# A change to a kernel

A Trainium2 kernel in raw Bass. Each change is traced through the code before it is run; then its result is given, and at the end why.

## The inputs

From the reference program:

~~~python
D_MODEL = 2048
BATCH = 1
SEQ = 256
DEPTH = 1
CTX_LEN = 256
GRID_W = 64
N_DIR = 2
D_MIX = D_MODEL
SSD_WIDTH = D_MIX // 2
GDN_WIDTH = D_MIX - SSD_WIDTH
SSD_HEAD_DIM = 64
SSD_HEADS = SSD_WIDTH // SSD_HEAD_DIM
SSD_GROUPS = 2
SSD_HEADS_PER_GROUP = SSD_HEADS // SSD_GROUPS
SSD_STATE = 128
SSD_CONV_DIM = SSD_WIDTH + 2 * SSD_GROUPS * SSD_STATE
GDN_HEAD_DIM = 128
GDN_HEADS = GDN_WIDTH // GDN_HEAD_DIM
GDN_CONV_DIM = 3 * GDN_WIDTH
CONV_K = 5
CHUNK = 128
EPS = 1e-6
OFF_XBC = D_MIX
OFF_DT = OFF_XBC + SSD_CONV_DIM
OFF_QKV = OFF_DT + N_DIR * SSD_HEADS
OFF_BETA = OFF_QKV + GDN_CONV_DIM
OFF_ALPHA = OFF_BETA + N_DIR * GDN_HEADS
IN_DIM = OFF_ALPHA + N_DIR * GDN_HEADS
DEPTH_2 = 2
ATTN_WIDTH = D_MODEL // 2
CONV_WIDTH = D_MODEL - ATTN_WIDTH
N_HEADS = 8
HEAD_DV = ATTN_WIDTH // N_HEADS
HEAD_DK = HEAD_DV // 2
N_CONV_GROUPS = 8
CONV_K_2 = 3
D_FF = 4 * D_MODEL
NUM_BUCKETS = 32
MAX_DISTANCE = 128
MAX_EXACT = NUM_BUCKETS // 2
Q_BLOCK = 128
NEG = -1e30
def setup_inputs(seed=0):
    out = dict(first_inputs(seed))
    for name, value in second_inputs(seed + 1).items():
        if name != "x":
            out[name + "_2"] = value
    return out
def setup_inputs(seed=0):
    import zlib
    import numpy as np
    out = dict(_drawn_inputs(seed))
    spreads = {}
    factors = {'conv_ssd_b': 4.064,
     'ssd_d': 2.739,
     'gdn_norm_w': 3.864,
     'q_norm_g_2': 7.083,
     'k_norm_g_2': 5.802,
     'lambda_q1_2': 2.673,
     'subln_g_2': 4.763}
    for name, (base, spread) in spreads.items():
        noise = np.random.default_rng([zlib.crc32(name.encode()), seed]).standard_normal(out[name].shape)
        drawn = base * np.exp(spread * noise) if base else spread * noise
        out[name] = jnp.asarray(drawn.astype(out[name].dtype))
    for name, factor in factors.items():
        out[name] = (out[name] * factor).astype(out[name].dtype)
    return out
~~~

## The kernel

This version passes the check below. Parts that the changes do not touch are left out, as marked.

~~~python
import math
import numpy as np
import concourse.bass as bass
from concourse import mybir
from contextlib import ExitStack
F32 = mybir.dt.float32
F32R = mybir.dt.float32r
ACT = mybir.ActivationFunctionType
ALU = mybir.AluOpType
AX = mybir.AxisListType
ds = bass.ds
P = 128
D = 2048
KT = D // P
L = 256
T = 512
C = T // P
ROW = 64
HG = 8
# ... lines 20 to 25 stand in the diff
DK = 64
BUCKETS = 32
# ... lines 28 to 35 stand in the diff
U_WOUT = U_SSD + 2 * TS
# ... lines 37 to 46 stand in the diff
N_CONST = KEEP + (6 + 2 * LEVELS) * P
DIST = 384
# ... lines 49 to 69 left out
    def put(name, k, a):
        at = CONST[name] + k * P
        out[:, at:at + P] = a
# ... lines 73 to 90 left out
def bucket_rows():
# ... lines 92 to 96 left out
    large = exact + (ratio * np.float32(BUCKETS - exact)).astype(np.int32)
# ... lines 98 to 103 stand in the diff
        self.n = c + i * (4 * groups)
        self.raw = c % RAW
        self.turn = c // RAW + i * groups
        self.slot = c % SPL
        self.bank = c % 2
    def ahead(self, k):
        return Unit(self.c + k, self.i, self.groups)
class Chain:
    def __init__(self, eng, sem):
        self.eng, self.sem, self.base, self.n = eng, sem, 0, 0
    def begin(self, i, per, start=0):
        self.before, self.per = self.base + self.n, per
        self.base, self.n = i * per + (self.before - start * per), 0
    def end(self, turns):
        assert self.n == self.per, f"{self.n} counted instructions in a turn, not {self.per}"
        self.base, self.n = self.before + turns * self.per, 0
    def add(self, instruction):
        instruction.then_inc(self.sem, 1)
        self.n += 1
    def wait(self):
        self.eng.wait_ge(self.sem, self.base + self.n)
    def link(self, instruction):
        self.add(instruction)
        self.wait()
def build(nc, stream, x_dram, const_dram, bucket_dram, par_dram, rel_dram, out_dram, scratch):
    ctx = ExitStack()
    with ctx:
        def sem(name):
            return ctx.enter_context(nc.semaphore(name))
        arena = ctx.enter_context(nc.sbuf_tensor("arena", [P, 53200], F32))
        top = {"at": 0}
        def put(name, cols, dt=F32, at=None):
            if at is None:
                at = top["at"]
                top["at"] = at + 4 * cols
            assert at + 4 * cols <= 4 * 53200, (name, at + 4 * cols - 4 * 53200)
            assert at % 32 == 0, (name, at)
            return nc.alloc_sbuf_tensor_at(name, [P, cols], dt, offset=ARENA0 + at)
        ARENA0 = nc.sbuf_base - 4 * 53200
        raw = [put(f"raw{r}", D) for r in range(RAW)]
        w_hi = [put(f"w_hi{s}", D, F32R) for s in range(SPL)]
        w_lo = [put(f"w_lo{s}", D, F32R) for s in range(SPL)]
        a_hi = put("a_hi", KT * T, F32R)
        a_lo = put("a_lo", KT * T, F32R)
        X_RES = top["at"]
# ... lines 149 to 151 left out
        by_dist = put("by_dist", DIST, at=4 * (RAW * D + 2 * SPL * D + 2 * KT * T + 16 + DIST))
        keep = put("keep", KEEP)
# ... lines 154 to 159 stand in the diff
        wk_s = put("wk_s", TS * 80)
        scans = top["at"]
        xr = put("xr", KT * T)
# ... lines 163 to 175 stand in the diff
        top["at"] = scans
        g_pad = [put(f"g_pad{j}", w) for j, w in enumerate((272, 528, 528))]
        g_acc = [put(f"g_acc{j}", w, at=X_RES + 4 * a) for j, (w, a) in enumerate(((264, 0), (520, 264), (520, 784)))]
# ... lines 179 to 204 left out
        s_C = put("s_C", 8 * P)
# ... lines 206 to 211 stand in the diff
        h_lo = put("h_lo", KT * L, F32R)
        mo = put("mo", KT * L, at=shared + 4 * KT * L)
        bias = put("bias", 2 * HEADS * L, at=4 * (RAW * D + 2 * SPL * D + KT * L))
# ... lines 215 to 232 left out
        psum = [ctx.enter_context(nc.psum_tensor(f"bank{k}", [P, 512], F32)) for k in range(8)]
        def K(name, k=0, w=P):
            at = CONST[name] + k * P
            return keep[:, at:at + w] if at < KEEP else masks[:, at - KEEP:at - KEEP + w]
        def par(name, k=0, w=1):
            at = PAR[name][0]
            return pars[:, ds(at + k, w)] if not isinstance(k, int) else pars[:, at + k:at + k + w]
# ... lines 240 to 247 stand in the diff
            vn_mm vn_ready s_mm s_ready o_mm osq_ready oss o_rs head_done bc_pad bc_conv bc_ready b_turned
# ... lines 249 to 254 left out
        S = {n: sem(n) for n in names}
        def split_act(act, u):
            act.wait_ge(raw_ready[u.raw], (u.turn + 1) * 16)
            if u.c >= SPL:
                act.wait_ge(unit_done, u.n - SPL + 1)
            act.copy(w_hi[u.slot][:], raw[u.raw][:]).then_inc(hi_ready, 1)
# ... lines 261 to 277 stand in the diff
            acc = psum[u.bank][:, 0:n]
            first, final = (order[0], order[-1]) if order else (0, KT - 1)
            for k in order or range(*part):
                if comes and k in comes[1]:
                    pe.wait_ge(comes[0], comes[1][k])
                wh, wl = (w[u.slot][:, k * P:(k + 1) * P] for w in (w_hi, w_lo))
                pe.matmul(acc, wh, lo[:, k, 0:n], start=(k == first), stop=False)
                pe.matmul(acc, wl, hi[:, k, 0:n], start=False, stop=False)
                last = pe.matmul(acc, wh, hi[:, k, 0:n], start=False, stop=(k == final))
            if part[1] == KT:
                last.then_inc(unit_done, 1)
        u_hi3, u_lo3 = (a[:].rearrange("p (k t) -> p k t", t=T) for a in (a_hi, a_lo))
        y_hi3, y_lo3 = (a[:, 0:KT * L].rearrange("p (k t) -> p k t", t=L) for a in (a_hi, a_lo))
        h_hi3, h_lo3 = (a[:].rearrange("p (k t) -> p k t", t=L) for a in (h_hi, h_lo))
        def leave(eng, k):
            eng.drain().then_inc(S["left"], 1)
            eng.wait_ge(S["left"], 4 * k)
        def d3(ap, n):
            return ap.rearrange("p (a b) -> p a b", b=n)
# ... lines 297 to 302 left out
        def bc(ap2, n):
            return ap2.unsqueeze(2).broadcast_to([P, ap2.shape[1], n])
# ... lines 305 to 307 left out
        def tiles(eng, g, per, body, own=None):
            if g == 0:
                with eng.Fori(0, 2) as i:
                    if own:
                        own.begin(i, per)
                    for t in range(2):
                        body(i, t, True)
                if own:
                    own.end(2)
            else:
                for t in range(4, TS):
                    body(0, t, t + 1 < TS)
# ... lines 320 to 330 left out
        def _(sp):
# ... lines 332 to 349 stand in the diff
                sp.dma_start(out_dram[q * 512:(q + 1) * 512, :].rearrange("(k p) t -> p k t", p=P),
                             d3(x_res[:, q * 4 * L:(q + 1) * 4 * L], L)).then_inc(S["out_done"], 16)
            sp.wait_ge(S["out_done"], 64)
            sp.wait_ge(S["rel_out"], 32)
        @block.gpsimd
        def _(pool):
            own = Chain(pool, S["pool_own"])
# ... lines 357 to 383 stand in the diff
            with pool.Fori(0, HG) as i:
                pool.wait_ge(S["s_ready"], i * 6 + 1)
                pool.tensor_copy(g_w[:], wk_g[:, ds(i * 48, 48)]).then_inc(S["gw_ready"], 1)
                pool.wait_ge(S["l_ready"], i + 1)
                for level in range(LEVELS):
# ... lines 389 to 392 left out
                    for d in range(2):
                        m = pool.tensor_tensor(d3(g_M[level % 2][:, d * 512:d * 512 + 512], P),
# ... lines 395 to 408 stand in the diff
            for e in range(1 + 2 * LAYERS):
# ... lines 410 to 414 left out
                src, ready, at = (mo, S["mo_ready"], 0) if e == 0 else (x_res, S["sx_upd"], (e - 1) * KT)
# ... lines 416 to 435 left out
        def _(pe):
# ... lines 437 to 447 left out
            pe.wait_ge(S["ld_par"], 32)
# ... lines 449 to 486 stand in the diff
                        unit_mm(pe, Unit(U_GDN + 4 + j, i), u_hi3, u_lo3, T if j in (1, 2) else L, part=(k0, k1))
# ... lines 488 to 531 left out
                for step in range(4):
# ... lines 533 to 549 left out
                    for d in range(2):
# ... lines 551 to 554 left out
                        if step < 3:
                            mm(psum[2 + d][:, 0:P], g_ke[:, b * P:(b + 1) * P], v, start=True, stop=True).then_inc(S["s_mm"], 1)
                        if step >= 2:
                            a = d * 2 + c
                            m = mm(psum[4][:, c * P:(c + 1) * P], v, g_A[:, a * P:(a + 1) * P],
                                   start=False, stop=(step == 3), skip_group_check=True)
                m.then_inc(S["o_mm"], 1)
# ... lines 562 to 573 stand in the diff
            unit_mm(pe, Unit(U_SSD + 1), u_hi3, u_lo3, L)
# ... lines 575 to 581 left out
            for g in range(2):
                def tile(i, t, more):
# ... lines 584 to 598 left out
# ... lines 599 to 604 stand in the diff
                        for c in range(2):
                            o = psum[7][e * 64:e * 64 + 64, c * P:(c + 1) * P]
                            for d in range(2):
# ... lines 608 to 611 left out
                                m = mm(o, s_H[:, s:s + 64], s_C[:, b * P:(b + 1) * P], start=False, stop=(d == 1),
                                       skip_group_check=True)
                    m.then_inc(S["y_mm"], 1)
                tiles(pe, g, 0, tile)
                pe.wait_ge(S["grp_sq"], g + 1)
# ... lines 617 to 623 stand in the diff
            pe.wait_ge(S["turned_ready"], 16)
            for k in range(8):
                if k >= 6:
                    pe.wait_ge(S["flip_read"], k - 5)
                mm(psum[2 + k % 6][:], K("flip"), turned[:, k * 512:(k + 1) * 512], start=True, stop=True).then_inc(S["flip_mm"], 1)
# ... lines 629 to 707 left out
        def _(act):
            own = Chain(act, S["act_own"])
            f = act.activation
            def root(out, in_, tmp, scale, last, bias=None):
                own.link(f(tmp, in_, ACT.Ln, bias=EPS_C, scale=scale))
# ... lines 713 to 761 stand in the diff
                bank = psum[v.bank]
                m = act.copy(rows4(g_pad[j][:, 2:PADW]), d3(bank[:, 0:L], ROW))
                if j:
                    m = act.copy(g_pad[j][:, PADW:PADW + L], bank[:, L:T])
                m.then_inc(S["pad_ready"], 1)
                split_act(act, v.ahead(2))
# ... lines 768 to 774 left out
            def head(i, more):
# ... lines 776 to 819 left out
                f(g_X[:, 0:L], psum[4][:, 0:L], ACT.Square).then_inc(S["osq_ready"], 1)
# ... lines 821 to 828 stand in the diff
            act.preload_act_table_set(LOG_EXP)
            with act.Fori(0, HG - 1) as i:
                own.begin(i, 3)
# ... lines 832 to 838 stand in the diff
                act.wait_ge(unit_done, u.n + 1)
# ... lines 840 to 873 left out
            for g in range(2):
                def tile(i, t, more):
# ... lines 876 to 878 left out
                    f(s_C[:, T:2 * T], psum[4][:], ACT.Exp).then_inc(S["s_exp"], 1)
# ... lines 880 to 883 left out
# ... lines 884 to 890 stand in the diff
            act.dma_start(d3(x_res[:], L), x_dram[:, 0:L].rearrange("(k p) t -> p k t", p=P)).then_inc(S["x_loaded"], 16)
            def projected4(i):
                for j in range(4):
                    u = Unit(U_WOUT + j, i)
                    act.wait_ge(unit_done, u.n + 1)
                    act.copy(mo[:, ds(i * (4 * L) + j * L, L)], psum[u.bank][:, 0:L]).then_inc(S["mo_ready"], 1)
# ... lines 897 to 921 left out
            for l in range(LAYERS):
# ... lines 923 to 987 left out
                for kind, q in MLP_ORDER:
                    def turn_(i, j):
                        u = Unit(c + j, i)
                        if kind == "up":
                            at = (l * FQ + q) * KT + j + 1
                            act.wait_ge(unit_done, u.n + 1)
                            f(hbuf[:, (j % 2) * L:(j % 2) * L + L], psum[u.bank][:, 0:L], ACT.Relu).then_inc(S["relu_ready"], 1)
                            split_act(act, u.ahead(2))
# ... lines 996 to 1004 stand in the diff
            own = Chain(dve, S["dve_own"])
            tt, ts, stt = dve.tensor_tensor, dve.tensor_scalar, dve.scalar_tensor_tensor
            def conv(pad, acc, n, weight):
                own.link(ts(acc[:, 0:n], pad[:, 0:n], weight(0), None, ALU.mult))
                for k in range(1, TAPS):
                    m = stt(acc[:, 0:n], pad[:, k:k + n], weight(k), acc[:, 0:n], ALU.mult, ALU.add)
# ... lines 1011 to 1042 stand in the diff
            dve.wait_ge(S["sm_soft"], 1)
# ... lines 1044 to 1049 stand in the diff
                b = d3(psum[3][:, d * 192:d * 192 + 192], 48)
                dve.tensor_copy(cum3[:, :, d * 16:d * 16 + 16], b[:, :, d * 16:d * 16 + 16])
# ... lines 1052 to 1057 stand in the diff
                return wk_g[:].rearrange("p (h k d c) -> p h k d c", k=6, d=2, c=C)[:, :, kind]
# ... lines 1059 to 1064 left out
            for d in range(2):
# ... lines 1066 to 1068 left out
                tt(head_cols(3)[:, :, d], by_head(tm3[:, :, 64:80])[:, :, d], by_head(exp3[:, :, 32:48])[:, :, d], ALU.mult)
# ... lines 1070 to 1090 stand in the diff
                for d in range(2):
# ... lines 1092 to 1150 left out
                dve.wait_ge(S["o_rs"], i + 1)
# ... lines 1152 to 1166 stand in the diff
                dve.wait_ge(S["bc_pad"], j + 1)
                if j:
                    dve.wait_ge(S["bc_ready"], j)
                conv(s_pad, s_acc, 520 if j < 2 else 262,
                     lambda k: par("conv_ssd", (8 + j) * TAPS + k)).then_inc(S["bc_conv"], 1)
            def conv_tile(i, t):
# ... lines 1173 to 1178 stand in the diff
            for g in range(2):
                def tile(i, t, more):
# ... lines 1181 to 1191 left out
# ... lines 1192 to 1197 stand in the diff
                    for d in range(2):
# ... lines 1199 to 1221 left out
                    dve.wait_ge(S["y_mm"], i * 2 + (t + 1))
# ... lines 1223 to 1234 stand in the diff
                tt(a_lo[:, x], x_res[:, x], a_hi[:, x], ALU.subtract).then_inc(S["y_ready"], 1)
            lam = d3(par("lam", 0, LAYERS * 4 * DK), DK)
            own.link(tt(d3(b_s[:, 0:4 * DK], DK), lam[:, 0:8:2], lam[:, 1:8:2], ALU.mult))
            dve.tensor_reduce(small[:, 16:20], d3(b_s[:, 0:4 * DK], DK), AX.X, ALU.add).then_inc(S["lam_d"], 1)
# ... lines 1239 to 1265 left out
                def low(g):
                    dve.wait_ge(S["h_hi_ready"], e * 8 + g + 1)
                    tt(h_lo[:, g * T:(g + 1) * T], hbuf[:, (g % 2) * T:(g % 2) * T + T], h_hi[:, g * T:(g + 1) * T],
                       ALU.subtract).then_inc(S["h_ready2"], 1)
# ... lines 1270 to 1279 left out
            for l in range(LAYERS):
# ... lines 1281 to 1345 left out
                def add_to_x(i, c, j, signal):
                    u = Unit(c + j, i)
                    dve.wait_ge(unit_done, u.n + 1)
                    x = x_res[:, ds(i * (4 * L) + j * L, L)]
# ... lines 1350 to 1356 stand in the diff
# ... lines 1357 to 1360 left out
                for kind, q in MLP_ORDER:
                    def turn_(i, j):
                        if kind == "up":
# ... lines 1364 to 1367 left out
                            tt(a_lo[:, tile], hbuf[:, (2 + j % 2) * L:(3 + j % 2) * L], a_hi[:, tile], ALU.subtract
# ... lines 1369 to 1375 stand in the diff
def run(eng, turn, last):
    with eng.Fori(0, 3 if last else 4) as i:
        for j in range(4):
            turn(i, j)
    if last:
        for j in range(4):
            turn(3, j)
# ... lines 1383 to 1385 left out
def kernel(**inputs):
# ... lines 1387 to 1397 left out
    z, x, bc = columns(w_in[:, 0:2048]), columns(w_in[:, xbc:xbc + 1024]), columns(w_in[:, xbc + 1024:dt])
# ... lines 1399 to 1413 left out
    stream = np.concatenate(parts)
# ... lines 1415 to 1418 left out
    def par(name, v):
        at, w = PAR[name]
        assert v.shape == (P, w), (name, v.shape)
        pars[:, at:at + w] = v
# ... lines 1423 to 1456 left out
    scratch = [nc.dram_tensor("by_distance", (2 * HEADS, DIST), F32, kind="Internal").ap(),
               nc.dram_tensor("bias_table", (P, 2 * HEADS * L), F32, kind="Internal").ap()]
# ... lines 1459 to 1461 left out
~~~

## The check

Each version is built for the chip and then run in the instruction-level simulator with its race detector on. The run must end, and the outputs must be finite and agree with the reference within bounds. A version can fail by a data race, a semaphore race, a deadlock, NaN or inf, wrong values, a read of memory that it has not written, or a refusal by the build. The simulator fills memory that was never written with NaN and refuses most reads of bytes that still belong to an earlier tile.

## Change 1, to the kernel above

~~~diff
--- before.py
+++ after.py
@@ -20,6 +20,7 @@
 TS = 8
 TAPS = 5
 EPS = 1e-6
+SMALL_AT = 7776
 BIG = 1e30
 LEVELS = 7
 HEADS = 8
@@ -28,8 +29,9 @@
 LAYERS = 2
 LOG_EXP = "natural_log_exp_and_others"
 FQ = 4
+N_GATE = 16
 U_ADA = 0
-U_SMALL = 48
+U_SMALL = 48 - N_GATE
 U_GDN = U_SMALL + 1
 U_BC = U_GDN + 4 * HG
 U_SSD = U_BC + 4
@@ -37,10 +39,12 @@
 U_LAYER = U_WOUT + KT
 N_IN2 = 6 * HEADS
 N_LAYER = N_IN2 + KT + 2 * FQ * KT
-N_UNITS = U_LAYER + LAYERS * N_LAYER
+N_SEQ = U_LAYER + LAYERS * N_LAYER
+N_UNITS = N_SEQ + N_GATE
 RAW = 4
 SPL = 2
-EARLY = 8
+PAIRS = 4
+GATE_ROW = 32
 CONST = {"ident": 0, "ones": P, "flip": 2 * P, "blk": 3 * P, "sel": 4 * P}
 KEEP = 4 * P + 8
 CONST.update({"tri": KEEP, "pos": KEEP + 2 * P, "neg": KEEP + 4 * P, "level": KEEP + 6 * P})
@@ -98,6 +102,12 @@
     bucket = np.where(n < exact, n, np.minimum(large, BUCKETS - 1))
     bucket = np.where(dist < 0, BUCKETS, bucket)
     return (np.arange(BUCKETS + 1)[:, None] == bucket[None, :]).astype(np.float32)
+def ada_group(g):
+    return g // 2 + (4 if g % 2 == 0 else 0)
+def stream_row(n):
+    if not isinstance(n, int):
+        return n + N_GATE
+    return ada_group(n // 4) * 4 + n % 4 if n < U_SMALL else n + N_GATE
 class Unit:
     def __init__(self, c, i=0, groups=1):
         self.c, self.i, self.groups = c, i, groups
@@ -154,6 +164,7 @@
         pars = put("pars", (N_PAR + 7) // 8 * 8)
         mods = put("mods", 96)
         cols = put("cols", 8)
+        cs = put("cs", 2 * KT)
         shared = top["at"]
         masks = put("masks", N_CONST - KEEP)
         wk_g = put("wk_g", HG * 48)
@@ -163,13 +174,12 @@
         xsq = put("xsq", 2 * T)
         rs1 = put("rs1", T)
         ln1 = put("ln1", T)
-        mrow = put("mrow", 512)
-        cs = put("cs", 2 * KT)
+        mrow = [put(f"mrow{k}", 512, at=X_RES + 4 * 2048 * k) for k in range(2)]
         c4 = put("c4", 4 * KT, F32R)
         coef = put("coef", 2 * KT)
-        top["at"] = scans
-        sm = put("sm", T)
-        sm_e = put("sm_e", T)
+        sm = put("sm", T, at=X_RES + 4 * 3072)
+        sm_e = put("sm_e", T, at=X_RES + 4 * 3584)
+        top["at"] = scans + 4 * SMALL_AT
         tm = put("tm", C * P)
         gcum, gtot, gend, gexp, gdec = (put(n, C * 48) for n in ("gcum", "gtot", "gend", "gexp", "gdec"))
         gmul = put("gmul", 8)
@@ -206,6 +216,8 @@
         s_H = put("s_H", 6 * P)
         s_y = put("s_y", L)
         s_r = put("s_r", L)
+        gate_raw = [put("gate_raw0", 1024, at=shared + 4 * 6 * P), put("gate_raw1", 1024)]
+        gate_acc = put("gate_acc", 512, at=shared + 4 * (6 * P + 1024))
         top["at"] = shared
         h_hi = put("h_hi", KT * L, F32R)
         turned = put("turned", KT * L, at=shared)
@@ -240,8 +252,11 @@
         IDENT, ONES = K("ident"), K("ones")
         EPS_C, QS_C, ONE_C, ZERO_C = (cols[:, k:k + 1] for k in range(4))
         raw_ready = [sem(f"raw_ready{r}") for r in range(RAW)]
+        ld_x = [sem(f"ld_x{r}") for r in range(4)]
+        gate_in = [sem(f"gate_in{r}") for r in range(2)]
         hi_ready, lo_ready, unit_done = sem("hi_ready"), sem("lo_ready"), sem("unit_done")
-        names = """ld_par ld_x ld_masks ld_rel half_hi cols_set c_silu c_ready sq1 x_sq x_sq_used ss1 rs1_ready xr_ready
+        names = """ld_par ld_masks ld_rel cols_set c_silu c_ready sq0 sq0_used x_sq x_sq_used ss1 rs1_ready coef_set shift_set
+            gate_used gate_mm
             mrow_ready ada_cols u_f32 u_hi u_ready sm_lin sm_soft sm_mul sm_beta sm_turned tm_ready sm_sums
             sm_cum sm_exp left pads_set pad_ready conv_done gw_ready g_rows g_ss sq_ready gr_ready kn_ready gram
             dpre dexp tok_used l_ready aq_ready m_ready x_mm xp_ready first_ut uu_mm ut_ready nw_mm nw_ready
@@ -261,17 +276,6 @@
         def split_dve(dve, u):
             dve.wait_ge(hi_ready, u.n + 1)
             dve.tensor_tensor(w_lo[u.slot][:], raw[u.raw][:], w_hi[u.slot][:], ALU.subtract).then_inc(lo_ready, 1)
-        def split_act_halves(act, u):
-            act.wait_ge(raw_ready[u.raw], (u.turn + 1) * 16)
-            if u.c >= SPL:
-                act.wait_ge(unit_done, u.n - SPL + 1)
-            act.copy(w_hi[u.slot][:, 0:D // 2], raw[u.raw][:, 0:D // 2]).then_inc(S["half_hi"], 1)
-            act.copy(w_hi[u.slot][:, D // 2:D], raw[u.raw][:, D // 2:D]).then_inc(hi_ready, 1)
-        def split_dve_halves(dve, u):
-            for half, ready in ((slice(0, D // 2), S["half_hi"]), (slice(D // 2, D), hi_ready)):
-                dve.wait_ge(ready, u.n + 1)
-                m = dve.tensor_tensor(w_lo[u.slot][:, half], raw[u.raw][:, half], w_hi[u.slot][:, half], ALU.subtract)
-            m.then_inc(lo_ready, 1)
         def unit_mm(pe, u, hi, lo, n, comes=None, order=None, part=(0, KT)):
             if part[0] == 0:
                 pe.wait_ge(lo_ready, u.n + 1)
@@ -332,18 +336,18 @@
             def load(n, r, wait):
                 if wait is not None:
                     sp.wait_ge(lo_ready, wait)
-                sp.dma_start(raw[r][:], stream[ds(n, 1) if not isinstance(n, int) else slice(n, n + 1)]
+                at = stream_row(n)
+                sp.dma_start(raw[r][:], stream[ds(at, 1) if not isinstance(at, int) else slice(at, at + 1)]
                              .rearrange("a p m -> p (a m)")).then_inc(raw_ready[r], 16)
-            for n in range(RAW):
-                load(n, n, None)
-            for r in range(RAW):
-                load(RAW + r, r, r + 1)
+            for r in range(4):
                 sp.dma_start(d3(xr[:, r * 4 * T:(r + 1) * 4 * T], T),
-                             x_dram[r * 512:(r + 1) * 512, :].rearrange("(k p) t -> p k t", p=P)).then_inc(S["ld_x"], 16)
-            with sp.Fori(2, N_UNITS // RAW) as i:
+                             x_dram[r * 512:(r + 1) * 512, :].rearrange("(k p) t -> p k t", p=P)).then_inc(ld_x[r], 16)
+            for n in range(U_SMALL + RAW):
+                load(n, n % RAW, n - RAW + 1 if n >= RAW else None)
+            with sp.Fori(U_SMALL // RAW + 1, N_SEQ // RAW) as i:
                 for r in range(RAW):
                     load(i * RAW + r, r, i * RAW + (r - RAW + 1))
-            for n in range(N_UNITS // RAW * RAW, N_UNITS):
+            for n in range(N_SEQ // RAW * RAW, N_SEQ):
                 load(n, n % RAW, n - RAW + 1)
             for q in range(4):
                 sp.wait_ge(S["x_final"], 4 * (q + 1))
@@ -357,27 +361,14 @@
             pool.dma_start(relb[0:BUCKETS, :], rel_dram).then_inc(S["ld_rel"], 16)
             pool.dma_start(onehot[0:BUCKETS + 1, :], bucket_dram).then_inc(S["ld_rel"], 16)
             pool.memset(relb[BUCKETS:BUCKETS + 1, :], -BIG).then_inc(S["rel_set"], 1)
-            pool.dma_start(masks[:], const_dram[:, KEEP:N_CONST]).then_inc(S["ld_masks"], 16)
             pool.wait_ge(S["rel_set"], 1)
             pool.memset(EPS_C, EPS)
             pool.memset(QS_C, -0.5 * math.log(HG * 16))
             pool.memset(ONE_C, 1.0)
             pool.memset(ZERO_C, 0.0).then_inc(S["cols_set"], 1)
-            own.add(pool.memset(xsq[:, T:2 * T], 0.0))
-            pool.wait_ge(S["ld_x"], 64)
-            with pool.Fori(0, KT) as i:
-                own.begin(i, 2)
-                x = xr[:, ds(i * T, T)]
-                own.link(pool.tensor_tensor(xsq[:, 0:T], x, x, ALU.mult))
-                own.link(pool.tensor_tensor(xsq[:, T:2 * T], xsq[:, T:2 * T], xsq[:, 0:T], ALU.add))
-            own.end(KT)
-            pool.tensor_copy(xsq[:, 0:T], xsq[:, T:2 * T]).then_inc(S["sq1"], 1)
-            pool.wait_ge(S["rs1_ready"], 1)
-            with pool.Fori(0, KT) as i:
-                x = xr[:, ds(i * T, T)]
-                pool.tensor_tensor(x, x, rs1[:], ALU.mult).then_inc(S["xr_ready"], 1)
-            leave(pool, 1)
-            leave(pool, 2)
+            pool.wait_ge(S["ss1"], 1)
+            pool.dma_start(masks[:], const_dram[:, KEEP:N_CONST]).then_inc(S["ld_masks"], 16)
+            pool.wait_ge(S["u_ready"], KT)
             for j in range(3):
                 last = pool.memset(g_pad[j][:], 0.0)
             last.then_inc(S["pads_set"], 1)
@@ -395,14 +386,23 @@
                                                d3(g_L[:, d * 512:d * 512 + 512], P),
                                                over(K("level", d * LEVELS + level), 4), ALU.mult)
                     m.then_inc(S["m_ready"], 1)
-            leave(pool, 3)
+            leave(pool, 1)
             pool.memset(s_pad[:], 0.0).then_inc(S["pads_set"], 1)
+            def gate_load(i, t, h):
+                row = i * 4 + (GATE_ROW + t * 2 + h // 2)
+                src = stream[ds(row, 1) if not isinstance(row, int) else slice(row, row + 1), :,
+                             (h % 2) * 1024:(h % 2 + 1) * 1024]
+                pool.dma_start(gate_raw[h % 2][:], src.rearrange("a p m -> p (a m)")).then_inc(gate_in[h % 2], 16)
             for g in range(2):
                 def columns_of(i, t, more):
                     pool.wait_ge(S["h_ready"], i * 2 + (t + 1))
                     pool.tensor_copy(s_w[:], wk_s[:, ds(i * 160 + t * 80, 80)]).then_inc(S["sw_ready"], 1)
+                    for h in range(4):
+                        if not (isinstance(i, int) and t < 4) and not (t == 0 and h < 2):
+                            pool.wait_ge(S["gate_used"], i * 8 + (t * 4 + h - 1))
+                        gate_load(i, t, h)
                 tiles(pool, g, 0, columns_of)
-            leave(pool, 4)
+            leave(pool, 2)
             pool.wait_ge(S["rel_out"], 16)
             pool.dma_start(d3(turned[:], L), bass.AP(scratch[0].tensor, 0, [[1, P], [DIST, 2 * HEADS], [1, L]])
                            ).then_inc(S["turned_ready"], 16)
@@ -449,38 +449,46 @@
             pe.wait_ge(S["ld_rel"], 32)
             pe.wait_ge(S["rel_set"], 1)
             mm(psum[5][0:16, 0:DIST], relb[0:BUCKETS + 1, :], onehot[0:BUCKETS + 1, :], start=True, stop=True).then_inc(S["rel_mm"], 1)
+            for k in range(KT):
+                pe.wait_ge(S["sq0"], k + 1)
+                m = mm(psum[4][:], ONES, xsq[:, (k % 2) * T:(k % 2 + 1) * T], start=(k == 0), stop=(k == KT - 1))
+                m.then_inc(S["sq0_used" if k < KT - 1 else "ss1"], 1)
             pe.wait_ge(S["c_ready"], 1)
-            def modulation(i):
+            def to_columns(g):
+                pe.wait_ge(S["mrow_ready"], g + 1)
+                for j in range(4):
+                    at = ada_group(g) * 8 + j * 2
+                    m = mm(psum[3][:, at:at + 2], mrow[g % 2][0:4, j * P:(j + 1) * P], K("sel", 0, 2)[0:4, :],
+                           start=True, stop=True)
+                m.then_inc(S["ada_cols"], 1)
+            for g in range(2 * PAIRS):
                 for q in range(4):
-                    u = Unit(q, i)
+                    u = Unit(4 * g + q)
                     for w, ready in ((w_hi, hi_ready), (w_lo, lo_ready)):
                         pe.wait_ge(ready, u.n + 1)
                         for k in range(4):
-                            m = mm(psum[2][0:4, :], c4[:, (q * 4 + k) * 4:(q * 4 + k) * 4 + 4], w[u.slot][:, k * 512:(k + 1) * 512],
+                            m = mm(psum[6 + g % 2][0:4, :], c4[:, (q * 4 + k) * 4:(q * 4 + k) * 4 + 4],
+                                   w[u.slot][:, k * 512:(k + 1) * 512],
                                    start=(q + k == 0 and w is w_hi), stop=(q * 4 + k == 15 and w is w_lo))
                     m.then_inc(unit_done, 1)
-                pe.wait_ge(S["mrow_ready"], i + 1)
-                for j in range(4):
-                    m = mm(psum[3][:, ds(i * 8 + j * 2, 2)], mrow[0:4, j * P:(j + 1) * P], K("sel", 0, 2)[0:4, :],
-                           start=True, stop=True)
-                m.then_inc(S["ada_cols"], 1)
-            with pe.Fori(0, EARLY) as i:
-                modulation(i)
-            pe.wait_ge(S["sq1"], 1)
-            mm(psum[4][:], ONES, xsq[:, 0:T], start=True, stop=True).then_inc(S["ss1"], 1)
-            with pe.Fori(EARLY, 12) as i:
-                modulation(i)
+                    if q == 2 and g:
+                        to_columns(g - 1)
+            to_columns(2 * PAIRS - 1)
+            def first_unit(j):
+                unit_mm(pe, Unit(U_GDN + j), u_hi3, u_lo3, T if j in (1, 2) else L)
             unit_mm(pe, Unit(U_SMALL), u_hi3, u_lo3, T, comes=(S["u_ready"], {k: k + 1 for k in range(KT)}))
-            leave(pe, 1)
+            first_unit(0)
             pe.wait_ge(S["sm_beta"], 1)
             turn(2, [sm_e[:, c * P:(c + 1) * P] for c in range(C)]).then_inc(S["sm_turned"], 1)
+            first_unit(1)
             pe.wait_ge(S["tm_ready"], 1)
             pe.wait_ge(S["ld_masks"], 16)
             log = d3(tm[:], P)[:, :, 0:48]
             for d in range(2):
                 mm(d3(psum[3][:, d * 192:d * 192 + 192], 48), K("tri", d), log, start=True, stop=True)
             mm(d3(psum[4][:, 0:192], 48), ONES, log, start=True, stop=True).then_inc(S["sm_sums"], 1)
-            leave(pe, 2)
+            first_unit(2)
+            first_unit(3)
             def head(i, more):
                 def ahead(j, k0, k1):
                     if more:
@@ -562,12 +570,10 @@
                 pe.wait_ge(S["osq_ready"], i + 1)
                 mm(psum[5][:, 0:L], ONES, g_X[:, 0:L], start=True, stop=True).then_inc(S["oss"], 1)
                 ahead(3, 14, KT)
-            for j in range(4):
-                unit_mm(pe, Unit(U_GDN + j), u_hi3, u_lo3, T if j in (1, 2) else L)
             with pe.Fori(0, HG - 1) as i:
                 head(i, True)
             head(HG - 1, False)
-            leave(pe, 3)
+            leave(pe, 1)
             for j in range(4):
                 unit_mm(pe, Unit(U_BC + j), u_hi3, u_lo3, T if j < 2 else L)
             unit_mm(pe, Unit(U_SSD), u_hi3, u_lo3, T)
@@ -599,6 +605,13 @@
                     m.then_inc(S["st_mm"], 1)
                     if more:
                         unit_mm(pe, nxt.ahead(1), u_hi3, u_lo3, L)
+                    if t % 2:
+                        pe.wait_ge(S["gate_used"], i * 8 + (t * 4 + 4))
+                        for j in range(4):
+                            at = L + 4 * (t // 2) + j
+                            m = mm(psum[7][:, ds(i * 4 + at, 1)] if not isinstance(i, int) else psum[7][:, at:at + 1],
+                                   gate_acc[:, j * P:(j + 1) * P], ONES[:, 0:1], start=True, stop=True, skip_group_check=True)
+                        m.then_inc(S["gate_mm"], 1)
                     pe.wait_ge(S["s_mc_ready"], i * 2 + (t + 1))
                     pe.wait_ge(S["h_ready"], i * 2 + (t + 2))
                     for e in range(2):
@@ -617,7 +630,7 @@
                 for k in range(4):
                     m = mm(psum[7][:, 0:L], ONES, s_M[:, k * L:(k + 1) * L], start=(k == 0), stop=(k == 3))
                 m.then_inc(S["grp_ss"], 1)
-            leave(pe, 4)
+            leave(pe, 2)
             quarters = (S["y_ready"], {4 * q: q + 1 for q in range(4)})
             for j in range(4):
                 unit_mm(pe, Unit(U_WOUT + j), y_hi3, y_lo3, L, None if j else quarters)
@@ -713,49 +726,6 @@
                 f(out, tmp, ACT.Exp, bias=ZERO_C if bias is None else bias, scale=-0.5).then_inc(S[last], 1)
             act.dma_start(keep[:], const_dram[:, 0:KEEP]).then_inc(S["ld_par"], 16)
             act.dma_start(pars[:, 0:N_PAR], par_dram).then_inc(S["ld_par"], 16)
-            act.wait_ge(S["ld_par"], 32)
-            act.wait_ge(S["cols_set"], 1)
-            own.link(f(cs[:], par("c", 0, 2 * KT), ACT.Silu))
-            act.copy(d3(c4[:], 4)[:, :, 0:2], d3(cs[:], 2)).then_inc(S["c_silu"], 1)
-            split_act_halves(act, Unit(0))
-            split_act_halves(act, Unit(1))
-            act.preload_act_table_set(LOG_EXP)
-            act.wait_ge(S["rel_copy"], 1)
-            act.dma_start(scratch[0], by_dist[0:16, :]).then_inc(S["rel_out"], 16)
-            def modulation(i):
-                for q in range(4):
-                    u = Unit(q, i)
-                    act.wait_ge(unit_done, u.n + 1)
-                    if q == 3:
-                        act.copy(mrow[0:4, :], psum[2][0:4, :]).then_inc(S["mrow_ready"], 1)
-                    split_act_halves(act, u.ahead(2))
-            with act.Fori(0, EARLY) as i:
-                modulation(i)
-            act.wait_ge(S["ss1"], 1)
-            root(rs1[:], psum[4][:], ln1[:], 1.0 / D, "rs1_ready")
-            with act.Fori(EARLY, 12) as i:
-                modulation(i)
-            for k in range(KT):
-                act.wait_ge(S["u_f32"], k + 1)
-                act.copy(a_hi[:, k * T:(k + 1) * T], xr[:, k * T:(k + 1) * T]).then_inc(S["u_hi"], 1)
-            leave(act, 1)
-            act.wait_ge(S["sm_lin"], 1)
-            own.link(f(sm_e[:], sm[:], ACT.Abs))
-            own.link(f(sm_e[:], sm_e[:], ACT.Exp, scale=-1.0))
-            f(gmul[:, 0:1], par("a_log"), ACT.Exp)
-            f(sm_e[:], sm_e[:], ACT.Ln, bias=ONE_C).then_inc(S["sm_soft"], 1)
-            split_act(act, Unit(U_SMALL + 2))
-            act.wait_ge(S["sm_mul"], 1)
-            f(sm_e[64:96, :], sm[64:96, :], ACT.Exp, scale=-1.0).then_inc(S["sm_beta"], 1)
-            act.wait_ge(S["sm_turned"], 1)
-            act.copy(tm[:], psum[2][:]).then_inc(S["tm_ready"], 1)
-            act.wait_ge(S["sm_cum"], 1)
-            f(gexp[:], gcum[:], ACT.Exp)
-            f(gdec[:], gtot[:], ACT.Exp)
-            f(gend[:], gend[:], ACT.Exp).then_inc(S["sm_exp"], 1)
-            leave(act, 2)
-            act.wait_ge(S["pads_set"], 1)
-            act.wait_ge(S["rel_out"], 16)
             def padded(u, j):
                 v = u.ahead(j)
                 act.wait_ge(unit_done, v.n + 1)
@@ -821,8 +791,61 @@
                 act.preload_act_table_set(LOG_EXP)
                 act.wait_ge(S["oss"], i + 1)
                 root(g_M[0][:, L:2 * L], psum[5][:, 0:L], g_M[0][:, 0:L], 1.0 / P, "o_rs")
-            for j in range(3):
-                padded(Unit(U_GDN), j)
+            act.wait_ge(S["cols_set"], 1)
+            for k in range(KT):
+                if k % 4 == 0:
+                    act.wait_ge(ld_x[k // 4], 16)
+                if k >= 2:
+                    act.wait_ge(S["sq0_used"], k - 1)
+                f(xsq[:, (k % 2) * T:(k % 2 + 1) * T], xr[:, k * T:(k + 1) * T], ACT.Square).then_inc(S["sq0"], 1)
+            act.wait_ge(S["ld_par"], 32)
+            own.link(f(cs[:], par("c", 0, 2 * KT), ACT.Silu))
+            act.copy(d3(c4[:], 4)[:, :, 0:2], d3(cs[:], 2)).then_inc(S["c_silu"], 1)
+            split_act(act, Unit(0))
+            split_act(act, Unit(1))
+            act.preload_act_table_set(LOG_EXP)
+            act.wait_ge(S["ss1"], 1)
+            root(rs1[:], psum[4][:], ln1[:], 1.0 / D, "rs1_ready")
+            act.wait_ge(S["rel_copy"], 1)
+            act.dma_start(scratch[0], by_dist[0:16, :]).then_inc(S["rel_out"], 16)
+            def modulation_row(g):
+                act.wait_ge(unit_done, 4 * g + 4)
+                act.copy(mrow[g % 2][0:4, :], psum[6 + g % 2][0:4, :]).then_inc(S["mrow_ready"], 1)
+            def high(k):
+                act.wait_ge(S["u_f32"], k + 1)
+                act.wait_ge(S["shift_set"], k // 4 + 1)
+                for v in range(2):
+                    x = slice(k * T + v * L, k * T + (v + 1) * L)
+                    m = f(a_hi[:, x], xr[:, x], ACT.Identity, bias=mods[:, 2 * k + v:2 * k + v + 1])
+                m.then_inc(S["u_hi"], 1)
+            for n in range(2, U_SMALL + 2):
+                split_act(act, Unit(n))
+                if n % 4 == 1 and n > 4:
+                    modulation_row(n // 4 - 1)
+                k = (n - 12) // 8 * 4 + n % 4
+                if n >= 12 and n % 8 >= 4:
+                    high(k)
+            for k in range(KT - 4, KT):
+                high(k)
+            act.wait_ge(S["sm_lin"], 1)
+            split_act(act, Unit(U_SMALL + 2))
+            own.link(f(sm_e[:], sm[:], ACT.Abs))
+            own.link(f(sm_e[:], sm_e[:], ACT.Exp, scale=-1.0))
+            f(gmul[:, 0:1], par("a_log"), ACT.Exp)
+            f(sm_e[:], sm_e[:], ACT.Ln, bias=ONE_C).then_inc(S["sm_soft"], 1)
+            act.wait_ge(S["sm_mul"], 1)
+            f(sm_e[64:96, :], sm[64:96, :], ACT.Exp, scale=-1.0).then_inc(S["sm_beta"], 1)
+            act.wait_ge(S["pads_set"], 1)
+            act.wait_ge(S["rel_out"], 16)
+            padded(Unit(U_GDN), 0)
+            act.wait_ge(S["sm_turned"], 1)
+            act.copy(tm[:], psum[2][:]).then_inc(S["tm_ready"], 1)
+            padded(Unit(U_GDN), 1)
+            act.wait_ge(S["sm_cum"], 1)
+            f(gexp[:], gcum[:], ACT.Exp)
+            f(gdec[:], gtot[:], ACT.Exp)
+            f(gend[:], gend[:], ACT.Exp).then_inc(S["sm_exp"], 1)
+            padded(Unit(U_GDN), 2)
             for j in range(3):
                 m = silu(0, 0, j)
             own.link(m)
@@ -832,7 +855,7 @@
                 head(i, True)
             own.end(HG - 1)
             head(HG - 1, False)
-            leave(act, 3)
+            leave(act, 1)
             act.wait_ge(S["pads_set"], 2)
             for j in range(4):
                 u = Unit(U_BC + j)
@@ -884,7 +907,7 @@
                 f(s_M[:], x_res[:, g * 4 * L:(g + 1) * 4 * L], ACT.Square).then_inc(S["grp_sq"], 1)
                 act.wait_ge(S["grp_ss"], g + 1)
                 root(s_y[:], psum[7][:, 0:L], s_r[:], 1.0 / 512, "grp_rs")
-            leave(act, 4)
+            leave(act, 2)
             for q in range(4):
                 act.copy(a_hi[:, q * 1024:(q + 1) * 1024], x_res[:, q * 1024:(q + 1) * 1024]).then_inc(S["y_hi"], 1)
             act.wait_ge(S["y_ready"], 4)
@@ -996,9 +1019,9 @@
                             act.wait_ge(S["sq_relu"], i * 4 + at)
                             tile = i * (4 * L) + ((q % 2) * KT + j) * L
                             act.copy(a_hi[:, ds(tile, L)], hbuf[:, (2 + j % 2) * L:(3 + j % 2) * L]).then_inc(S["hi_relu"], 1)
-                        elif not isinstance(i, int) or u.c + i * 4 + 2 < N_UNITS:
+                        elif not isinstance(i, int) or u.c + i * 4 + 2 < N_SEQ:
                             split_act(act, u.ahead(2))
-                    run(act, turn_, c + KT == N_UNITS)
+                    run(act, turn_, c + KT == N_SEQ)
                     c += KT
         @block.vector
         def _(dve):
@@ -1011,32 +1034,55 @@
                     if k < TAPS - 1:
                         own.link(m)
                 return m
+            def conv_head(i, h, j):
+                dve.wait_ge(S["pad_ready"], i * 3 + (h * 3 + j + 1))
+                conv(g_pad[j], g_acc[j], 520 if j else 262,
+                     lambda k: par("conv_gdn", i * TAPS + ((j * HG + h) * TAPS + k))).then_inc(S["conv_done"], 1)
             dve.wait_ge(S["c_silu"], 1)
             tt(d3(c4[:], 4)[:, :, 2:4], d3(cs[:], 2), d3(c4[:], 4)[:, :, 0:2], ALU.subtract).then_inc(S["c_ready"], 1)
             dve.wait_ge(S["rel_mm"], 1)
             dve.tensor_copy(by_dist[0:16, :], psum[5][0:16, 0:DIST]).then_inc(S["rel_copy"], 1)
-            split_dve_halves(dve, Unit(0))
-            split_dve_halves(dve, Unit(1))
-            with dve.Fori(0, 12) as i:
-                for q in range(4):
-                    split_dve_halves(dve, Unit(q + 2, i))
-            dve.wait_ge(S["ada_cols"], 12)
-            dve.wait_ge(S["xr_ready"], KT)
-            own.link(tt(d3(mods[:], 2), d3(psum[3][:, 0:96], 2), bc(par("b_ada", 0, 48), 2), ALU.add))
-            own.link(stt(d3(coef[:], 2), d3(mods[:, 32:64], 2), 1.0, bc(par("pre", 0, KT), 2), ALU.add, ALU.mult))
+            split_dve(dve, Unit(0))
+            split_dve(dve, Unit(1))
+            def coefs(p):
+                dve.wait_ge(S["ada_cols"], 2 * p + 1)
+                x = slice(32 + 8 * p, 40 + 8 * p)
+                own.link(tt(d3(mods[:, x], 2), d3(psum[3][:, x], 2), bc(par("b_ada", 16 + 4 * p, 4), 2), ALU.add))
+                own.link(stt(d3(coef[:, 8 * p:8 * p + 8], 2), d3(mods[:, x], 2), 1.0, bc(par("pre", 4 * p, 4), 2),
+                             ALU.add, ALU.mult))
+            def shifts(p):
+                dve.wait_ge(S["ada_cols"], 2 * p + 2)
+                x = slice(8 * p, 8 * p + 8)
+                tt(d3(mods[:, x], 2), d3(psum[3][:, x], 2), bc(par("b_ada", 4 * p, 4), 2), ALU.add).then_inc(S["shift_set"], 1)
+                dve.wait_ge(S["shift_set"], p + 1)
+            def scaled(k):
+                for v in range(2):
+                    x = xr[:, k * T + v * L:k * T + (v + 1) * L]
+                    m = stt(x, x, coef[:, 2 * k + v:2 * k + v + 1], rs1[:, v * L:(v + 1) * L], ALU.mult, ALU.mult)
+                m.then_inc(S["u_f32"], 1)
             def low(k):
                 dve.wait_ge(S["u_hi"], k + 1)
-                tt(a_lo[:, k * T:(k + 1) * T], xr[:, k * T:(k + 1) * T], a_hi[:, k * T:(k + 1) * T],
-                   ALU.subtract).then_inc(S["u_ready"], 1)
-            for k in range(KT):
                 for v in range(2):
-                    x = xr[:, k * T + v * L:k * T + (v + 1) * L]
-                    m = ts(x, x, coef[:, 2 * k + v:2 * k + v + 1], mods[:, 2 * k + v:2 * k + v + 1], ALU.mult, ALU.add)
-                m.then_inc(S["u_f32"], 1)
-                if k:
-                    low(k - 1)
-            low(KT - 1)
-            leave(dve, 1)
+                    x = slice(k * T + v * L, k * T + (v + 1) * L)
+                    m = stt(a_lo[:, x], xr[:, x], mods[:, 2 * k + v:2 * k + v + 1], a_hi[:, x], ALU.add, ALU.subtract)
+                m.then_inc(S["u_ready"], 1)
+            for n in range(2, U_SMALL + 2):
+                split_dve(dve, Unit(n))
+                if n == 7:
+                    dve.wait_ge(S["rs1_ready"], 1)
+                if n % 8 == 7:
+                    coefs(n // 8)
+                if n % 8 == 3 and n > 8:
+                    shifts(n // 8 - 1)
+                if n >= 8 and n % 8 < 4 and n < U_SMALL:
+                    scaled((n // 8 - 1) * 4 + n % 8)
+                if n >= 13 and (n - 13) % 8 < 4 and n < U_SMALL:
+                    low((n - 13) // 8 * 4 + (n - 13) % 8)
+            for k in range(KT - 4, KT):
+                scaled(k)
+            shifts(PAIRS - 1)
+            for k in range(KT - 4, KT):
+                low(k)
             dve.wait_ge(unit_done, U_SMALL + 1)
             ts(sm[:], psum[0][:], par("sign"), par("dt_bias"), ALU.mult, ALU.add).then_inc(S["sm_lin"], 1)
             split_dve(dve, Unit(U_SMALL + 2))
@@ -1044,6 +1090,9 @@
             own.add(stt(sm[:], sm[:], 0.0, sm_e[:], ALU.max, ALU.add))
             own.link(tt(gmul[:, 1:2], gmul[:, 0:1], par("mul"), ALU.mult))
             ts(sm_e[:], sm[:], gmul[:, 1:2], None, ALU.mult).then_inc(S["sm_mul"], 1)
+            dve.wait_ge(S["ld_masks"], 16)
+            split_dve(dve, Unit(U_GDN + 2))
+            conv_head(0, 0, 0)
             dve.wait_ge(S["sm_sums"], 1)
             cum3, tot3, end3, exp3, dec3 = (d3(a[:], 48) for a in (gcum, gtot, gend, gexp, gdec))
             for d in range(2):
@@ -1052,6 +1101,8 @@
                 own.add(dve.tensor_copy(cum3[:, :, 32 + d * 8:40 + d * 8], b[:, :, 32 + d * 8:40 + d * 8]))
             own.link(dve.tensor_copy(gtot[:], psum[4][:, 0:192]))
             tt(gend[:], gtot[:], gcum[:], ALU.subtract).then_inc(S["sm_cum"], 1)
+            split_dve(dve, Unit(U_GDN + 3))
+            conv_head(0, 0, 1)
             dve.wait_ge(S["sm_exp"], 1)
             tm3 = d3(tm[:], P)
             def head_cols(kind, k=0):
@@ -1070,21 +1121,15 @@
                 for kind, a in ((0, tm3[:, :, 0:32]), (1, cum3[:, :, 0:32]), (2, tm3[:, :, 96:128]), (4, dec3[:, :, 0:32])):
                     dve.tensor_copy(tile_cols(kind, d), by_tile(a, d))
                 tt(tile_cols(3, d), by_tile(tm3[:, :, 96:128], d), by_tile(end3[:, :, 0:32], d), ALU.mult)
-            leave(dve, 2)
             dve.memset(g_S[:, 0:P], 0.0).then_inc(S["head_done"], 1)
             dve.memset(g_S[:, P:2 * P], 0.0).then_inc(S["tile_done"], 1)
             dve.memset(g_vn[:, 0:P], 0.0).then_inc(S["s_ready"], 1)
             dve.memset(g_vn[:, P:2 * P], 0.0).then_inc(S["h_ready"], 1)
-            dve.wait_ge(S["ld_masks"], 16)
             def col(kind, d, c):
                 k = kind * 8 + d * 4 + c
                 return g_w[:, k:k + 1]
             def cols4(kind, d):
                 return g_w[:, kind * 8 + d * 4:kind * 8 + d * 4 + 4]
-            def conv_head(i, h, j):
-                dve.wait_ge(S["pad_ready"], i * 3 + (h * 3 + j + 1))
-                conv(g_pad[j], g_acc[j], 520 if j else 262,
-                     lambda k: par("conv_gdn", i * TAPS + ((j * HG + h) * TAPS + k))).then_inc(S["conv_done"], 1)
             def head(i, more):
                 u = Unit(U_GDN, i)
                 dve.wait_ge(S["g_rows"], i + 1)
@@ -1152,15 +1197,14 @@
                 own.link(stt(g_vn[:], psum[4][:, 0:L], par("gdn_norm"), g_M[0][:, L:2 * L], ALU.mult, ALU.mult))
                 z = x_res[:, ds(i * L + HG * L, L)]
                 tt(z, z, g_vn[:], ALU.mult).then_inc(S["head_done"], 1)
-            for j in range(3):
-                split_dve(dve, Unit(U_GDN + j + 2))
-                conv_head(0, 0, j)
+            split_dve(dve, Unit(U_GDN + 4))
+            conv_head(0, 0, 2)
             with dve.Fori(0, HG - 1) as i:
                 own.begin(i, 13)
                 head(i, True)
             own.end(HG - 1)
             head(HG - 1, False)
-            leave(dve, 3)
+            leave(dve, 1)
             dve.wait_ge(S["pads_set"], 2)
             for j in range(4):
                 split_dve(dve, Unit(U_BC + j + 2))
@@ -1173,6 +1217,20 @@
                 dve.wait_ge(S["sx_pad"], i * 2 + (t + 1))
                 conv(s_pad, s_acc, 520, lambda k: par("conv_ssd", i * (2 * TAPS) + (t * TAPS + k))).then_inc(S["sx_conv"], 1)
                 split_dve(dve, Unit(U_SSD + 2 * t + 2, i))
+            def gate_sums(i, t):
+                for h in range(4):
+                    dve.wait_ge(gate_in[h % 2], i * 64 + 16 * (2 * t + h // 2 + 1))
+                    for k in range(2):
+                        kt = (t % 2) * 8 + h * 2 + k
+                        w, c = gate_raw[h % 2][:, k * 512:(k + 1) * 512], cs[:, 2 * kt:2 * kt + 1]
+                        if kt == 0:
+                            m = ts(gate_acc[:], w, c, None, ALU.mult)
+                        else:
+                            m = stt(gate_acc[:], w, c, gate_acc[:], ALU.mult, ALU.add)
+                        if k == 0:
+                            own.link(m)
+                    m.then_inc(S["gate_used"], 1)
+                    dve.wait_ge(S["gate_used"], i * 8 + (4 * t + h + 1))
             dve.wait_ge(S["bc_ready"], 4)
             conv_tile(0, 0)
             dve.wait_ge(S["bc_tok"], 1)
@@ -1192,6 +1250,7 @@
                     for d in range(2):
                         m = tt(d3(s_de[:, d * T:(d + 1) * T], 64), d3(psum[2][:], 64), bc(s_w[:, 48 + d * 8:56 + d * 8], 64), ALU.mult)
                     m.then_inc(S["s_de_ready"], 1)
+                    gate_sums(i, t)
                     for d in range(2):
                         tt(d3(s_dt[:, d * L:(d + 1) * L], 64), d3(psum[2][:, 0:L], 64), bc(s_w[:, 32 + d * 8:36 + d * 8], 64), ALU.mult)
                     dve.wait_ge(S["st_mm"], i * 2 + (t + 1))
@@ -1223,12 +1282,14 @@
                     own.link(stt(s_y[:], s_x[t % 2][:, 0:L], par("skip", i * 2 + t), psum[7][:, 0:L], ALU.mult, ALU.add))
                     z = x_res[:, ds(i * (2 * L) + t * L, L)]
                     tt(z, z, s_y[:], ALU.mult).then_inc(S["tile_done"], 1)
-                tiles(dve, g, 2 * 11, tile, own)
+                tiles(dve, g, 2 * 15, tile, own)
                 dve.wait_ge(S["grp_rs"], g + 1)
                 for k in range(4):
                     x = x_res[:, (g * 4 + k) * L:(g * 4 + k + 1) * L]
                     stt(x, x, par("ssd_norm", g * 4 + k), s_y[:], ALU.mult, ALU.mult)
-            leave(dve, 4)
+            dve.wait_ge(S["gate_mm"], 4)
+            tt(mods[:, 64:96:2], psum[7][:, L:L + KT], par("b_ada", 32, KT), ALU.add)
+            leave(dve, 2)
             for q in range(4):
                 dve.wait_ge(S["y_hi"], q + 1)
                 x = slice(q * 1024, (q + 1) * 1024)
@@ -1350,7 +1411,7 @@
                     m = tt(x, x, psum[u.bank][:, 0:L], ALU.add)
                     if signal:
                         m.then_inc(S[signal], 1)
-                    if not isinstance(i, int) or u.c + i * 4 + 2 < N_UNITS:
+                    if not isinstance(i, int) or u.c + i * 4 + 2 < N_SEQ:
                         split_dve(dve, u.ahead(2))
                 with dve.Fori(0, KT // 4) as i:
                     for j in range(4):
@@ -1369,7 +1430,7 @@
                                ).then_inc(S["mlp_ready"], 1)
                         else:
                             add_to_x(i, c, j, None if q < 3 else "sx_upd" if l + 1 < LAYERS else "x_final")
-                    run(dve, turn_, c + KT == N_UNITS)
+                    run(dve, turn_, c + KT == N_SEQ)
                     c += KT
 def lam_init(l):
     return 0.8 - 0.6 * math.exp(-0.3 * l)
~~~

### Trace

1. The diff in order.
- Constants: `U_SMALL` 48 to 32, `N_SEQ`, `N_GATE`, `GATE_ROW`; `ada_group` and `stream_row` permute stream rows.
- Layout: `cs` moves ahead of `shared`; `mrow` becomes two buffers at `X_RES + 4 * 2048 * k`; `sm`, `sm_e` move into the `X_RES` area; `tm` and its successors start at `scans + 4 * SMALL_AT`; `gate_raw`, `gate_acc` are new.
- Semaphores: `ld_x` becomes an array; `gate_in`, an array too, `sq0`, `shift_set`, `gate_used`, `gate_mm` are new. The half splits go.
- SP: x loads come first, then 36 unrolled unit loads and a loop from 9.
- Pool: the squares and `xr` scaling go, masks load after `ss1`, gate loads are added, two `leave` calls go.
- PE: squares summed in bank 4, eight modulation groups in banks 6 and 7, `to_columns` in bank 3, gate columns in bank 7.
- ACT: squares, unrolled splits, `modulation_row`, `high`, and interleaved small work.
- DVE: `coefs`, `shifts`, `scaled`, `low`, `gate_sums`; chain length 22 to 30; tail limits use `N_SEQ`.

2. Stream rows. Even g gives groups 4 to 7, odd g gives 0 to 3, and n >= 32 maps to n + 16. Unit 0 reads row 16, unit 4 row 0, unit 32 row 48. Gate rows 32 to 47 remain. The SP loop starts at 9, so at unit 36, just after the unrolled 0 to 35. The mapping closes.

3. Is bank 3 read by DVE while PE writes it? `to_columns(0)` follows unit 6 and `coefs(0)` follows `split_dve(Unit(7))`. `to_columns(1)` follows unit 10, whose `lo_ready` needs DVE past that linked read. `shifts(0)` sits at n=11, before the split of unit 14 that `to_columns(2)` needs. A middle pair, p=2, has the reads at n=23 and 27 and the next writes after units 26 and 30. Closed.

4. Banks 6 and 7: row g is copied by ACT at n=4g+5. Group g+2 begins with unit 4g+8, and PE has by then passed `to_columns(g)`, which waits `mrow_ready` g+1. The last row, g=7, comes at n=33, inside the range. Closed.

5. Who else owns the new `mrow` bytes? Up to `X_RES` the arena holds RAW*D + 2*SPL*D + 2*KT*T words. `by_dist` stands at that sum plus 16 + DIST, so at words 400 to 783 of the `X_RES` area. `mrow[0]` takes words 0 to 511 there. Words 400 to 511 on partitions 0 to 3 belong to both. `mrow[1]` at 2048, `sm` at 3072 and `sm_e` at 3584 miss it.

6. Is the overlap ordered? DVE writes `by_dist[0:16, :]` and raises `rel_copy`. ACT waits for that and issues `act.dma_start(scratch[0], by_dist[0:16, :]).then_inc(S["rel_out"], 16)`. ACT then reaches n=5 and runs `act.copy(mrow[g % 2][0:4, :], psum[6 + g % 2][0:4, :])` with g=0. Its wait is `unit_done` 4. That count comes from PE, whose chain runs through `hi_ready`, `lo_ready`, `raw_ready` and `c_ready`; none carries `rel_out`. ACT's own `act.wait_ge(S["rel_out"], 16)` stands after `sm_beta`, far later, and Pool's and SP's are later still. The Trainium skill's page "DMA: Bandwidth & Descriptors" says the full completion count is what shows a DMA has finished; issue from ACT does not order a later ACT write. So the DMA's read of `by_dist` and the write of `mrow[0]` have no order. In the earlier code `mrow` lay in the scans area, and `rel_out` was awaited before `padded`, which guards the `g_acc` overlap of the same bytes. The finding stands, although four unit splits would usually leave the DMA ample time.

7. Do the low parts all come? `high` runs for k=0..3 at n=12..15, 4..7 at 20..23, 8..11 at 28..31, then 12..15 after the loop. `scaled` gives 0..3, 4..7, 8..11 at n=8, 16, 24 onward, then 12..15. `low` needs `n >= 13 and (n - 13) % 8 < 4 and n < U_SMALL`: n=13..16 give 0..3, n=21..24 give 4..7, n=29..31 give 8, 9, 10. k=11 falls on n=32, which `n < U_SMALL` excludes. The tail runs only 12..15. So `low(11)` never runs and `u_ready` ends at 15.

8. Consequence: PE at k=11 passes `u_ready` 12 by the increment of `low(12)` and reads unwritten `a_lo` words. At k=15 it waits for 16 for ever, and Pool's `u_ready` wait of KT hangs as well. This is certain, but comes after unit 31, while step 6 occurs after unit 3.

9. Gate path. Each `gate_in` semaphore gets two loads per tile, so i=1 adds 64, as waited. For i=1, t=0, h<2 no `gate_used` wait is made; is the buffer free? `h_ready` 3 is waited, and DVE's own wait for `st_mm`, which stands only after `gate_sums`, comes before each tile's `h_ready` increment. Closed. Four links per tile make 11 + 4 = 15, so 30 per turn.

10. `gate_acc` is read by PE before `y_mm`, which DVE awaits before the next tile's sums. Columns L + 0, 4, 8, 12 give 16, and `gate_mm` reaches 4. `gate_raw0` and `gate_acc` lie on level masks at words 768 to 2303 of 2560, dead after the first `leave`. The four engines each leave twice, matching 4 and 8. Closed.

11. Small work: PE `first_unit(1)` needs the split of unit 34, which both engines make before `sm_beta`; unit 35 is split in `padded` 0, unit 36 in `padded` 1. No cycle appears. Whether GDN buffers reach `tm` at word 7776 depends on lines left out.

12. Weighing. The missing `low(11)` is certain and brings an unwritten read and, if the run gets past that read, a hang. Earlier in the run, the unordered pair on `by_dist` and `mrow[0]` exists on every schedule as a lack of ordering, and the race detector would meet it at the first modulation row. The forecast is a data race first, with the hang as the chief alternative.

Verdict before the run: it fails with a data race (chance of passing: 3 in 100).

### Result

The version failed with a data race.

~~~text
RaceCondition: Single-core race (core 0)
WRITE(mrow0_75) without proper synchronization with prior op READ(by_dist_62) that updates rel_out to 16, but this WRITE only waited on rel_out >= 0. The prior op is SDMA packets on HWDGE queue of Activation (qActDynamicHW) engines 0,1,2,3,4,5,6,7,8,9,10,11,12,13,14,15 (#2 on engine 0).
Prior Instruction I-10453 : ACT DMACopy wait:S[rel_copy]>=1 out=[dt.float32@by_distance_set:[[384, 16], [1, 384]]] in=[dt.float32@by_dist_62_set:[[384, 16], [1, 384]]] queue=qActDynamicHW mode=Copy oob_is_err=True cce_op=AluOpType.bypass single_packet=False ant_dge_precooked=True  update:S[rel_out]+=16
Current Instruction I-10467 : ACT TensorCopy wait:S[unit_done]>=4 out=[dt.float32@mrow0_75_set:[[512, 4], [1, 512]]] in=[dt.float32@bank6_set:[[512, 4], [1, 512]]]  update:S[mrow_ready]++1
~~~

## Trying a fix

Step 6 found it: mrow0_75's write waits only unit_done 4 while the DMA still reads by_dist_62; rel_out 16 must precede it. Step 7's missing low(11) needs its bound widened. Contrary to step 3, coefs(3) and to_columns(7) are unordered on bank 3; PE needs lo_ready 33.

~~~diff
--- before.py
+++ after.py
@@ -474,4 +474,5 @@
                     if q == 2 and g:
                         to_columns(g - 1)
+            pe.wait_ge(lo_ready, U_SMALL + 1)
             to_columns(2 * PAIRS - 1)
             def first_unit(j):
@@ -810,4 +811,6 @@
             act.dma_start(scratch[0], by_dist[0:16, :]).then_inc(S["rel_out"], 16)
             def modulation_row(g):
+                if g == 0:
+                    act.wait_ge(S["rel_out"], 16)
                 act.wait_ge(unit_done, 4 * g + 4)
                 act.copy(mrow[g % 2][0:4, :], psum[6 + g % 2][0:4, :]).then_inc(S["mrow_ready"], 1)
@@ -1077,5 +1080,5 @@
                 if n >= 8 and n % 8 < 4 and n < U_SMALL:
                     scaled((n // 8 - 1) * 4 + n % 8)
-                if n >= 13 and (n - 13) % 8 < 4 and n < U_SMALL:
+                if n >= 13 and (n - 13) % 8 < 4 and n <= U_SMALL:
                     low((n - 13) // 8 * 4 + (n - 13) % 8)
             for k in range(KT - 4, KT):
~~~

The DMA's full count now stands before the first mrow write, and its issue depends on nothing after that wait. low(11) runs at n=32, when high(11) at n=31 can be reached, so u_ready gets to 16. The split of unit 32 follows coefs(3) and needs only unit_done 31, so PE's added wait closes no cycle. The main risk is a hidden overlap between tm and buffers in left-out lines, or a race where the two leave calls went. Chance of passing: 72 in 100.

The patched version passed the check.

The pass confirms the three hunks together, not each alone; the patched version was not run on a chip. The patch cures the fault: ACT gives up running its first row copy beside the DMA, and PE holds `to_columns(7)` for the split of unit 32. The forecast's "needs only unit_done 31" is too narrow: that split also waits for `hi_ready` 33, and ACT's high part for `raw_ready`. No further place to mend shows.

## Why change 1 failed

The rule is the Trainium skill's DMA page: only the full completion count shows that a DMA has finished, so issue order on ACT does not protect its source. Before the change `mrow` stood in the scans area, clear of `by_dist`.

Two further faults are read from the code; no run showed either alone. A range guard in a pipelined loop has to admit the last index whose work falls inside the loop, unless the tail runs that part; otherwise a counted part never comes. And when one engine reads and another writes the same PSUM bank in the same 32-partition quadrant, the two accesses need an order, even at different columns; for the last pair, no later group's split gives that order.

On a chip a late DMA could send modulation values into the distance table behind the attention bias; the unit splits between the two may make that rare, but nothing forbids it (not run).

The trace in hindsight. The forecast of a data race was right. Steps 5 and 6 decided it.

Step 3 is false: its "Closed." covers only pairs up to p=2. At n=31, DVE splits unit 31 before `coefs(3)` reads bank 3. PE needs that split, then `mrow_ready` 8, to write bank 3 in `to_columns(7)`; ACT's path to that count does not pass through `coefs(3)`. No run showed this pair by itself. The patched version makes PE wait for the split of unit 32, which DVE makes after `coefs(3)`.

Steps 7 and 8 recount correctly. The first result does not reach that hang; the patched version widens the guard to `n <= U_SMALL`, and its run ended.

Step 9's `h_ready` order and step 11's `tm` placement rest partly on left-out lines. Step 6's remark on usual timing is a guess.

To carry over. When a buffer is given a fixed address over another one, compute both word ranges. Where they share bytes, require the first write by a compute engine to follow the completion of every earlier access to them, which for a DMA its full semaphore count shows. In software-pipelined unrolled loops, run the last pair as well as a middle one, since its ordering and its range guard can differ.
